# A change to a kernel

A Trainium2 kernel in Tile. Each change is traced through the code before it is run; then its result is given, and at the end why.

## The inputs

From the reference program:

~~~python
D_MODEL = 1024
BATCH = 1
SEQ = 1024
DEPTH = 2
DEC_BATCH = 1
DEC_SEQ = 64
PAST_LEN = 512
CHUNK = 64
N_MIXERS = 2
N_CONV_LAYERS = (DEPTH + 1) // 2
N_MLA_LAYERS = DEPTH // 2
CONV_WIDTH = 3
CONV_DIM = D_MODEL
N_HEADS = 16
QK_NOPE_DIM = 64
QK_ROPE_DIM = 32
V_HEAD_DIM = 64
QK_DIM = QK_NOPE_DIM + QK_ROPE_DIM
Q_LORA_RANK = 256
KV_LORA_RANK = 128
MLA_GATE_DIM = N_HEADS * V_HEAD_DIM
MLA_IN_DIM = Q_LORA_RANK + KV_LORA_RANK + QK_ROPE_DIM + MLA_GATE_DIM
ROPE_THETA = 10000.0
Q_BLOCK = 128
EPS = 1e-6
SM_SCALE = QK_DIM ** -0.5
NEG_INF = -1e30
kernel_name = "hybrid_shortconv_mla_stream_step"
_drawn_inputs = setup_inputs
def setup_inputs(seed: int = 0) -> dict:
    key = jax.random.key(seed)
    ks = jax.random.split(key, 20)
    f32 = jnp.float32
    def nrm(k, shape, scale):
        return jax.random.normal(k, shape, f32) * scale
    return {
        "x_prompt": nrm(ks[0], (BATCH, SEQ, D_MODEL), 1.0),
        "x_sample": nrm(ks[1], (DEC_BATCH, DEC_SEQ, D_MODEL), 1.0),
        "state_conv": nrm(ks[2], (N_CONV_LAYERS, DEC_BATCH, CONV_WIDTH - 1, CONV_DIM), 1.0),
        "cache_ckv": nrm(ks[3], (N_MLA_LAYERS, DEC_BATCH, PAST_LEN, KV_LORA_RANK), 1.0),
        "cache_krope": nrm(ks[4], (N_MLA_LAYERS, DEC_BATCH, PAST_LEN, QK_ROPE_DIM), 1.0),
        "norm_g": 1.0 + nrm(ks[5], (DEPTH, D_MODEL), 0.05),
        "final_norm_g": 1.0 + nrm(ks[6], (D_MODEL,), 0.05),
        "conv_w_in": nrm(ks[7], (N_CONV_LAYERS, D_MODEL, 4 * CONV_DIM), D_MODEL ** -0.5),
        "conv_w": nrm(ks[8], (N_CONV_LAYERS, CONV_WIDTH, CONV_DIM), CONV_WIDTH ** -0.5),
        "conv_w_out": nrm(ks[9], (N_CONV_LAYERS, CONV_DIM, D_MODEL), CONV_DIM ** -0.5),
        "mla_w_in": nrm(ks[10], (N_MLA_LAYERS, D_MODEL, MLA_IN_DIM), D_MODEL ** -0.5),
        "mla_q_norm_g": 1.0 + nrm(ks[11], (N_MLA_LAYERS, Q_LORA_RANK), 0.05),
        "mla_w_qb": nrm(ks[12], (N_MLA_LAYERS, Q_LORA_RANK, N_HEADS * QK_DIM), Q_LORA_RANK ** -0.5),
        "mla_kv_norm_g": 1.0 + nrm(ks[13], (N_MLA_LAYERS, KV_LORA_RANK), 0.05),
        "mla_w_kvb": nrm(ks[14], (N_MLA_LAYERS, KV_LORA_RANK, N_HEADS * (QK_NOPE_DIM + V_HEAD_DIM)), KV_LORA_RANK ** -0.5),
        "mla_w_out": nrm(ks[15], (N_MLA_LAYERS, MLA_GATE_DIM, D_MODEL), MLA_GATE_DIM ** -0.5),
    }
def setup_inputs(seed=0):
    import zlib
    import numpy as np
    out = dict(_drawn_inputs(seed))
    spreads = {}
    factors = {'cache_krope': 3.106, 'mla_q_norm_g': 8.0}
    for name, (base, spread) in spreads.items():
        noise = np.random.default_rng([zlib.crc32(name.encode()), seed]).standard_normal(out[name].shape)
        drawn = base * np.exp(spread * noise) if base else spread * noise
        out[name] = __import__('jax').numpy.asarray(drawn.astype(out[name].dtype))
    for name, factor in factors.items():
        out[name] = (out[name] * factor).astype(out[name].dtype)
    return out
~~~

## The kernel

This version passes the check below. Parts that the changes do not touch are left out, as marked.

~~~python
from contextlib import ExitStack
import numpy as np
import concourse.bass as bass
import concourse.tile as tile
from concourse import mybir
from concourse.masks import make_identity
from concourse._compat import with_exitstack
F32 = mybir.dt.float32
F32R = mybir.dt.float32r
I32 = mybir.dt.int32
AF = mybir.ActivationFunctionType
ALU = mybir.AluOpType
AX = mybir.AxisListType
PSUM = bass.MemoryType.PSUM
D = 1024
SEQ = 1024
DEC = 64
PAST = 512
T = SEQ + DEC
P = 128
KD = D // P
H = 16
NOPE, ROPE, VD = 64, 32, 64
QKD = NOPE + ROPE
QL, KVL = 256, 128
EPS = 1e-6
SM_SCALE = QKD ** -0.5
KEYS_S = PAST + DEC
CH = 64
NQT = SEQ // P
MASK_ROWS = SEQ // P
C_ST, C_CW, C_NG, C_FG, C_QG, C_KG = 0, 16, 40, 56, 64, 66
N_SMALL = 67
def r32(ap):
    return ap.bitcast(F32)
@with_exitstack
def kernel_body(ctx, tc, xT, small, w1, w2, w3, w3r, wpair, wqr, wv, wkT, w4,
# ... lines 38 to 40 left out
    V, A, G, PE, SP = nc.vector, nc.scalar, nc.gpsimd, nc.tensor, nc.sync
    x1_d = nc.dram_tensor("x1_scratch", (KD, P, T), F32, kind="Internal").ap()
    qr_d = nc.dram_tensor("qr_scratch", (2, H, ROPE, T), F32, kind="Internal").ap()
    const = ctx.enter_context(tc.tile_pool(name="const", bufs=1))
    pool_ps = [tc.alloc_tile_pool(name="ps_a", bufs=1, space=PSUM)]
    wp = [tc.alloc_tile_pool(name="wpool", bufs=1, side="right")]
    cnt = [0]
    def nm(s):
        cnt[0] += 1
        return f"{s}_{cnt[0]}"
    banks = {"g": 8}
    def gps(tag="g"):
        return pool_ps[0].tile([P, 512], F32, tag=tag, name=nm(tag), bufs=banks[tag])
    def sps():
        return pool_ps[0].tile([P, 1024], F32, tag="s", name=nm("s"), bufs=banks["s"])
    def new_psum(name, **tags):
        pool_ps[0].release()
        pool_ps[0] = tc.alloc_tile_pool(name=name, bufs=1, space=PSUM, reuse_waits="tile")
        banks.clear()
        banks.update(tags)
    sm = const.tile([P, N_SMALL + 2], F32, name="sm")
    SP.dma_start(out=sm[:, :N_SMALL], in_=small)
    ident = const.tile([P, P], F32, name="ident")
    make_identity(nc, ident)
    ones = const.tile([P, P], F32, name="ones")
    V.memset(ones, 1.0)
    gq = sm[:, N_SMALL:N_SMALL + 2]
    V.tensor_scalar_mul(gq, sm[:, C_QG:C_QG + 2], SM_SCALE)
    WN = [1024]
    def load_w(src, n, view=None, into=None, lo_engine=None):
        raw = wp[0].tile([P, WN[0]], F32, tag="wraw", name=nm("wraw"), bufs=3)
        if into is None:
            hi = wp[0].tile([P, WN[0]], F32R, tag="whi", name=nm("whi"), bufs=2)
            lo = wp[0].tile([P, WN[0]], F32R, tag="wlo", name=nm("wlo"), bufs=2)
        else:
            hi, lo = into
        dst = raw[:, :n] if view is None else view(raw[:, :n])
        SP.dma_start(out=dst, in_=src)
        A.copy(out=hi[:, :n], in_=raw[:, :n])
        (lo_engine or G).tensor_sub(lo[:, :n], raw[:, :n], r32(hi[:, :n]))
        return hi, lo
    def mm(ps, lhsT, rhs, start, stop):
        PE.matmul(ps, lhsT, rhs, start=start, stop=stop)
    def gemm(ps, wh, wl, xh, xl, nk):
        for k in range(nk):
            mm(ps, wh(k), xh(k), k == 0, False)
            mm(ps, wh(k), xl(k), False, False)
            mm(ps, wl(k), xh(k), False, k == nk - 1)
    def rstd(accs, out, n, width, tag="g"):
        offs = list(range(0, width - P, P)) + [width - P]
        nb = len(offs)
        p_ = gps(tag)
        for j, o in enumerate(offs):
            for i, acc in enumerate(accs):
                mm(p_[:, j:j + 1], acc[:, o:o + P], ones[:, 0:1], i == 0, i == len(accs) - 1)
        v, y, t = (const.tile([P, 9], F32, tag=k, name=nm(k), bufs=1)[:, :nb] for k in ("rsv", "rsy", "rst"))
        V.tensor_scalar(v, p_[:, :nb], 1.0 / n, EPS, op0=ALU.mult, op1=ALU.add)
        V.tensor_scalar(t.bitcast(I32), v.bitcast(I32), 1, None, op0=ALU.logical_shift_right)
        V.tensor_scalar(y.bitcast(I32), t.bitcast(I32), -1.0, float(0x5F3759DF), op0=ALU.mult, op1=ALU.add)
        for _ in range(3):
            V.tensor_mul(t, y, y)
            V.scalar_tensor_tensor(t, t, -0.5, v, op0=ALU.mult, op1=ALU.mult)
            V.scalar_tensor_tensor(y, t, 1.5, y, op0=ALU.add, op1=ALU.mult)
        return lambda: spread(y, offs, out, width, tag)
    def spread(y, offs, out, width, tag):
        nb = len(offs)
        for j0 in range(0, nb, 4):
            p_ = gps(tag)
            b0 = offs[j0]
            for j in range(j0, min(j0 + 4, nb)):
                dg = const.tile([P, P], F32, tag="dg", name=nm("dg"), bufs=2)
                V.tensor_scalar_mul(dg, ident, y[:, j:j + 1])
                o = offs[j] - b0
                mm(p_[:, o:o + P], ones, dg, True, True)
            b1 = min(b0 + 512, width)
            A.copy(out=out[:, b0:b1], in_=p_[:, :b1 - b0])
    CHK = [(0, 384), (384, 768), (768, T)]
    pX = tc.alloc_tile_pool(name="pX", bufs=1, side="right")
    XH = pX.tile([P, KD, T], F32R, name="XH")
    XL = pX.tile([P, KD, T], F32R, name="XL")
    p1 = tc.alloc_tile_pool(name="p1", bufs=1)
    YH = p1.tile([P, KD, T], F32R, name="YH")
    YL = p1.tile([P, KD, T], F32R, name="YL")
    rb = p1.tile([P, T], F32, name="rb")
    rb2 = p1.tile([P, T], F32, name="rb2")
    nconv = p1.tile([P, KD, 4], F32, name="nconv")
    def load_x(c):
        c0, c1 = CHK[c]
        n = c1 - c0
        for k in range(KD):
            s = p1.tile([P, 384], F32, tag="xst", name=nm("xst"), bufs=4)
# ... lines 132 to 137 left out
            else:
                q = p1.tile([P, 384], F32, tag="tA", name=nm("sq"), bufs=2)
                A.activation(out=q[:, :n], in_=s[:, :n], func=AF.Square)
                V.tensor_add(rb[:, c0:c1], rb[:, c0:c1], q[:, :n])
    def finish_x(c):
        c0, c1 = CHK[c]
        end = rstd([rb[:, c0:c1]], rb[:, c0:c1], D, c1 - c0)
        def rest():
            end()
            V.tensor_mul(rb2[:, c0:c1], rb[:, c0:c1], rb[:, c0:c1])
        return rest
    def conv_mm(c, W):
        c0, c1 = CHK[c]
        n = c1 - c0
        wh, wl = W
        ps_ = gps()
        gemm(ps_[:, :n],
             lambda k: wh[:, k * P:(k + 1) * P], lambda k: wl[:, k * P:(k + 1) * P],
             lambda k: XH[:, k, c0:c1], lambda k: XL[:, k, c0:c1], KD)
        return ps_
    def conv_evac(ct, u, zt, part, c, ps_):
        c0, c1 = CHK[c]
# ... lines 160 to 172 left out
        elif part == 3:
            z = p1.tile([P, 384], F32, tag="tZ", name=nm("z"), bufs=3)
# ... lines 175 to 178 left out
        else:
            z = zt[c]
            cv = p1.tile([P, 384], F32, tag="tC", name=nm("cv"), bufs=2)
# ... lines 182 to 192 left out
    PARTS = [1, 2, 3, 0]
    for ct in range(KD):
        u = p1.tile([P, SEQ + DEC + 4], F32, tag="u", name=nm("u"), bufs=2)
# ... lines 196 to 198 left out
        if ct == 0:
            W = {}
# ... lines 201 to 217 left out
        else:
            for part in PARTS:
                W = load_w(w1[ct][part], 1024)
                for c in range(3):
                    conv_evac(ct, u, zt, part, c, conv_mm(c, W))
    SP.dma_start(out=o_conv, in_=nconv.rearrange("p a b -> p (a b)"))
    acc1 = const.tile([P, T], F32, name="acc1")
    for dt in range(KD):
        wh, wl = load_w(w2[dt], 1024)
        xr = p1.tile([P, T + 4], F32, tag="u", name=nm("xr"), bufs=2)
        SP.dma_start(out=xr[:, :T], in_=xT[dt])
        g = sm[:, C_NG + 8 + dt:C_NG + 9 + dt]
        for c, (c0, c1) in enumerate(CHK):
# ... lines 231 to 240 left out
            else:
                q = p1.tile([P, 384], F32, tag="tA", name=nm("sq"), bufs=2)
                A.activation(out=q[:, :n], in_=xr[:, c0:c1], func=AF.Square)
                V.tensor_add(acc1[:, c0:c1], acc1[:, c0:c1], q[:, :n])
        SP.dma_start(out=x1_d[dt], in_=xr[:, :T])
    p1.release()
    new_psum("ps_b", z=2, g=2, s=2)
    ZQ, ZS = 1, (1, 1, 2, 1, 1, 1)
    pz = tc.alloc_tile_pool(name="pz", bufs=1, reuse_waits="tile")
    SZ = pz.tile([P, KD, T], F32, name="SZ")
    pq = tc.alloc_tile_pool(name="pq", bufs=1, reuse_waits="tile")
    QNH = pq.tile([P, 2, SEQ], F32R, name="QNH")
    QNL = pq.tile([P, 2, SEQ], F32R, name="QNL")
    CKH = pq.tile([P, SEQ], F32R, name="CKH")
    CKL = pq.tile([P, SEQ], F32R, name="CKL")
    KR = pq.tile([P, SEQ], F32R, name="KR")
    KR64 = slice(64, 96)
    p3 = tc.alloc_tile_pool(name="p3", bufs=1, reuse_waits="tile")
    QNS = p3.tile([P, 2, 2, DEC], F32R, name="QNS")
    CSH = p3.tile([P, KEYS_S], F32R, name="CSH")
    CSL = p3.tile([P, KEYS_S], F32R, name="CSL")
    CNH = p3.tile([P, 5, P], F32R, name="CNH")
    CNL = p3.tile([P, 5, P], F32R, name="CNL")
    KSR = p3.tile([96, KEYS_S], F32R, name="KSR")
    QSR = p3.tile([96, H, DEC], F32R, name="QSR")
    p3t = tc.alloc_tile_pool(name="p3t", bufs=1, reuse_waits="tile")
# ... lines 267 to 270 left out
    SP.dma_start(out=cosb, in_=cosT)
    SP.dma_start(out=sinb, in_=sinT)
    SHUF = [(i + 16) % 32 for i in range(32)]
    r1 = acc1
    def xg(ps, wh, wl, c0, c1):
        gemm(ps, lambda k: wh[:, k * P:(k + 1) * P], lambda k: wl[:, k * P:(k + 1) * P],
             lambda k: XH[:, k, c0:c1], lambda k: XL[:, k, c0:c1], KD)
    def split(hi, lo, src):
        A.copy(out=hi, in_=src)
        V.tensor_sub(lo, src, r32(hi))
    def z_stream():
        W = {0: load_w(w3[3], 1024)}
# ... lines 283 to 298 left out
    def Z(n):
        for _ in range(n):
            next(zs, None)
    end = rstd([acc1], r1, D, T)
    lat = {}
    def latent_mm(f, c):
        c0, c1 = CHK[c]
        if c == 0:
            lat[f] = load_w(w3[f], 1024)
        ps = gps("z")[:, :c1 - c0]
        xg(ps, *lat[f], c0, c1)
        return ps
    def latent_evac(f, c, ps):
        c0, c1 = CHK[c]
        V.tensor_mul(ql[f][:, c0:c1], ps, r1[:, c0:c1])
    held = [latent_mm(0, 0), latent_mm(0, 1)]
# ... lines 315 to 321 left out
    bq = p3t.tile([P, T], F32, name="bq")
    A.activation(out=aq, in_=ql[0], func=AF.Square)
    A.activation(out=bq, in_=ql[1], func=AF.Square)
    latent_evac(2, 0, latent_mm(2, 0))
    end = rstd([aq, bq], aq, QL, T)
# ... lines 327 to 332 left out
    A.activation(out=bq, in_=ql[2], func=AF.Square)
    wr = wp[0].tile([P, 1024], F32, tag="wraw", name="wr_raw", bufs=3)
    SP.dma_start(out=wr[:, :KD * ROPE], in_=w3r)
    wrs = wp[0].tile([P, 1024], F32R, tag="whi", name="wrs", bufs=2)
# ... lines 337 to 339 left out
    for c, (c0, c1) in enumerate(CHK):
        n = c1 - c0
        ps = gps("z")
# ... lines 343 to 345 left out
        t1 = p3t.tile([P, 512], F32, tag="qt1", name=nm("kt1"), bufs=2)[:ROPE]
        t2 = p3t.tile([P, 512], F32, tag="qt2", name=nm("kt2"), bufs=2)[:ROPE]
        A.copy(out=t1[:, :n], in_=ps[ROPE:2 * ROPE, :n])
# ... lines 349 to 357 left out
    end = rstd([bq], bq, KVL, T)
    SP.dma_start(out=o_kr, in_=kr)
    split(KR[0:32, :], KR[32:64, :], kr[:, :SEQ])
    def q_rope(g, c):
        c0, c1 = [(0, 512), (512, 1024), (1024, T)][c]
        n = c1 - c0
        if c != 1:
            raw = wp[0].tile([P, 1024], F32, tag="wraw", name=nm("wraw"), bufs=3)
            wh = p3t.tile([P, 256], F32R, tag="wqh", name=nm("wqh"), bufs=2)
            wl = p3t.tile([P, 256], F32R, tag="wql", name=nm("wql"), bufs=2)
# ... lines 368 to 370 left out
        wh, wl = lat["q"]
        ps = gps()
# ... lines 373 to 377 left out
        t1 = p3t.tile([P, 512], F32, tag="qt1", name=nm("qt1"), bufs=2)
        t2 = p3t.tile([P, 512], F32, tag="qt2", name=nm("qt2"), bufs=2)
# ... lines 380 to 383 left out
        qh = p3t.tile([P, 512], F32R, tag="qrh", name=nm("qrh"), bufs=2)
        qlo = p3t.tile([P, 512], F32R, tag="qrl", name=nm("qrl"), bufs=1)
        A.copy(out=qh[:, :n], in_=t1[:, :n])
# ... lines 387 to 392 left out
    for s, rows in ((0, slice(0, 32)), (1, slice(32, 64)), (0, slice(64, 96))):
        SP.dma_start(out=r32(QSR[rows]), in_=qr_d[s, :, :, SEQ:].rearrange("h r t -> r h t"))
# ... lines 395 to 397 left out
    SP.dma_start(out=o_ckv, in_=ql[2])
    SP.dma_start(out=kall[:, :PAST], in_=kropeT)
    V.tensor_copy(kall[:, PAST:], kr[:, SEQ:])
    A.copy(out=KSR[0:32, :], in_=kall)
    A.copy(out=KSR[32:64, :], in_=kall)
    V.tensor_sub(KSR[64:96, :], kall, r32(KSR[32:64, :]))
    craw = wp[0].tile([P, 1024], F32, tag="wraw", name="craw", bufs=3)
    SP.dma_start(out=craw[:, :PAST], in_=cacheT)
    SP.dma_start(out=craw[:, PAST:], in_=cacheN)
    A.copy(out=CSH[:, :PAST], in_=craw[:, :PAST])
    G.tensor_sub(CSL[:, :PAST], craw[:, :PAST], r32(CSH[:, :PAST]))
    cn3 = craw[:, PAST:].rearrange("p (j f) -> p j f", f=P)
    A.copy(out=CNH[:, 0:4, :], in_=cn3)
# ... lines 411 to 416 left out
    ps = gps()
    PE.transpose(out=ps[:DEC, :P], in_=ql[2][:, SEQ:], identity=ident)
    split(CNH[:DEC, 4, :], CNL[:DEC, 4, :], ps[:DEC, :P])
    p3t.release()
    pS = tc.alloc_tile_pool(name="pS", bufs=1, reuse_waits="tile")
    def softmax(S3, n, Pt, rows=P):
        st = const.tile([P, 4], F32, tag="st", name=nm("st"), bufs=4)
        V.tensor_reduce(out=st[:, 0:1], in_=S3, axis=AX.XY, op=ALU.max, negate=True)
        A.activation(out=Pt, in_=S3, func=AF.Exp, bias=st[:, 0:1], accum_out=st[:, 1:2])
        V.reciprocal(st[:, 2:3], st[:, 1:2])
        G.tensor_scalar(Pt, Pt, st[:, 2:3], 1.0, op0=ALU.mult, op1=ALU.mult)
    PSH = pS.tile([P, 5, 2 * P], F32R, name="PSH")
    PSL = pS.tile([P, 5, 2 * P], F32R, name="PSL")
    os_ = const.tile([P, 8, DEC], F32, name="os_")
    def add_halves(out, ps3):
        A.copy(out=out, in_=ps3[:, :, 1, :])
        V.tensor_add(out, ps3[:, :, 0, :], out)
    def sample_q(half):
        wh, wl = load_w(wpair[4 * half:4 * half + 4, :, 0:256].rearrange("h p f -> p h f"), 1024,
                        lambda t: t.rearrange("p (h f) -> p h f", f=256))
        ps = gps()
# ... lines 438 to 443 left out
        t = pS.tile([P, 4, DEC], F32, tag="qt", name=nm("qst"))
        add_halves(t, ps.rearrange("p (j a t) -> p j a t", a=2, t=DEC))
        QS = pS.tile([P, 4, 2, DEC], F32R, tag="QS", name=nm("QS"))
        split(QS[:, :, 0, :], QS[:, :, 1, :], t)
        return QS
    def sample_quarter(qd, QS):
        raw = wp[0].tile([P, 1024], F32, tag="wraw", name=nm("wraw"), bufs=3)
        wsh = pS.tile([P, 2, 256], F32R, tag="wsh", name=nm("wsh"))
        wsl = pS.tile([P, 2, 256], F32R, tag="wsl", name=nm("wsl"))
        raw = raw[:, :512].rearrange("p (a f) -> p a f", a=2)
        for a, src in enumerate((wkT, wv)):
            SP.dma_start(out=raw[:, a, :], in_=src[:, qd * 256:(qd + 1) * 256])
        A.copy(out=wsh, in_=raw)
# ... lines 457 to 467 left out
        t = pS.tile([P, 4, DEC], F32, tag="qt", name=nm("qat"))
# ... lines 469 to 471 left out
        QAH = pS.tile([P, 4, DEC], F32R, tag="qh", name=nm("QAH"))
        QAL = pS.tile([P, 4, DEC], F32R, tag="ql", name=nm("QAL"))
# ... lines 474 to 477 left out
        for g in range(2):
            S = sps()
# ... lines 480 to 489 left out
            Pt = pS.tile([P, KEYS_S], F32, tag="Ps", name=nm("Ps"), bufs=2)
# ... lines 491 to 493 left out
        for g in range(2):
# ... lines 495 to 499 left out
            tp = gps()
            PE.transpose(out=tp[:DEC, :P], in_=Pt[:, PAST:], identity=ident)
            split(PSH[:DEC, 4, g * P:(g + 1) * P], PSL[:DEC, 4, g * P:(g + 1) * P], tp[:DEC, :P])
            Z(ZS[3 + g])
        ps = gps()
        for j in range(5):
            r = slice(0, P if j < 4 else DEC)
            mm(ps[:, :256], CNH[r, j, :], PSH[r, j, :], j == 0, False)
            mm(ps[:, :256], CNH[r, j, :], PSL[r, j, :], False, False)
            mm(ps[:, :256], CNL[r, j, :], PSH[r, j, :], False, j == 4)
        OLH = pS.tile([P, 2 * P], F32R, tag="qh", name=nm("OLH"))
        OLL = pS.tile([P, 2 * P], F32R, tag="ql", name=nm("OLL"))
        split(OLH, OLL, ps[:, :256])
        Z(ZS[5])
        ps = gps()
        for j in range(2):
            o = ps[:, j * P:(j + 1) * P]
            mm(o, wvh[:, j * P:(j + 1) * P], OLH[:, j * P:(j + 1) * P], True, False)
            mm(o, wvh[:, j * P:(j + 1) * P], OLL[:, j * P:(j + 1) * P], False, False)
            mm(o, wvl[:, j * P:(j + 1) * P], OLH[:, j * P:(j + 1) * P], False, True)
        p4 = ps[:, :256].rearrange("p (j a t) -> p j a t", a=2, t=DEC)
        for a in range(2):
            rows = slice(64 * a, 64 * a + 64)
            A.copy(out=os_[rows, 2 * qd:2 * qd + 2, :], in_=p4[rows, :, a, :])
    for qd in range(4):
        if qd % 2 == 0:
            QS = sample_q(qd // 2)
        sample_quarter(qd, QS)
    pS.release()
    p3.release()
    NQ = 3
    QB, KB = {}, {}
    pk = tc.alloc_tile_pool(name="pk", bufs=1, reuse_waits="tile")
    for i in (0, 1):
        KB[i] = pk.tile([P, 2, SEQ], F32R, name=f"KB{i}")
        QB[i] = pk.tile([P, 2, SEQ], F32R, name=f"QB{i}")
    MR = slice(96, 96 + MASK_ROWS)
    def fixed_rows(i):
        mst = pk.tile([P, 2, 512], F32R, tag="stg", name=nm("mst"), bufs=2)
        m2 = r32(mst).rearrange("p a b -> p (a b)")
        SP.dma_start(out=m2[0:MASK_ROWS], in_=qmask)
        SP.dma_start(out=m2[32:32 + MASK_ROWS], in_=kmask)
        V.tensor_copy(QB[i][MR, 0, :], m2[0:MASK_ROWS])
        V.tensor_copy(KB[i][MR, 0, :], m2[32:32 + MASK_ROWS])
        V.tensor_copy(KB[i][KR64, 0, :], r32(KR[0:32, :]))
        V.tensor_copy(KB[i][KR64, 1, :], r32(KR[32:64, :]))
    for i in (0, 1):
        fixed_rows(i)
    def gen_qk(hp):
        wh, wl = load_w(wpair[hp], 384)
        for j in range(2):
            h = 2 * hp + j
            for s in range(2):
                SP.dma_start(out=r32(QB[h % NQ][KR64, s, :]), in_=qr_d[s, h, :, :SEQ])
        def step(kind, c):
            cs = slice(c * 512, (c + 1) * 512)
            ps = gps()
            if kind == "k":
                gemm(ps, lambda k: wh[:, 256:384], lambda k: wl[:, 256:384],
                     lambda k: CKH[:, cs], lambda k: CKL[:, cs], 1)
            else:
                gemm(ps, lambda k: wh[:, k * P:(k + 1) * P], lambda k: wl[:, k * P:(k + 1) * P],
                     lambda k: QNH[:, k, cs], lambda k: QNL[:, k, cs], 2)
            stg = pk.tile([P, 2, 512], F32R, tag="stg", name=nm("stg"), bufs=2)
            split(stg[:, 0, :], stg[:, 1, :], ps)
            for j in range(2):
                dst = (KB if kind == "k" else QB)[(2 * hp + j) % NQ]
                SP.dma_start(out=r32(dst[0:64, :, cs]), in_=r32(stg[64 * j:64 * j + 64]))
        return [lambda kind=kind, c=c: step(kind, c) for c in range(2) for kind in "kq"]
    for f in gen_qk(0):
        f()
        Z(2)
    Z(99)
    for f in range(KD):
        A.activation(out=SZ[:, f, :], in_=SZ[:, f, :], func=AF.Silu)
        G.tensor_mul(SZ[:, f, SEQ:], SZ[:, f, SEQ:], os_[:, f, :])
    new_psum("ps_c", g=4, s=2)
    pX.release()
    wp[0].release()
    WN[0] = 384
    wp[0] = tc.alloc_tile_pool(name="wpool2", bufs=1, side="right", reuse_waits="tile")
    pk2 = tc.alloc_tile_pool(name="pk2", bufs=1, side="right", reuse_waits="tile")
    KB[2] = pk2.tile([P, 2, SEQ], F32R, name="KB2")
    QB[2] = pk2.tile([P, 2, SEQ], F32R, name="QB2")
    fixed_rows(2)
    pa = tc.alloc_tile_pool(name="pa", bufs=1, reuse_waits="tile")
    def gen_v(qd):
        VB = [pa.tile([P, NQT, 2, P], F32R, tag="VB", name=nm("VB"), bufs=3) for _ in range(2)]
        wh, wl = load_w(wv[:, qd * 256:(qd + 1) * 256], 256)
        def step(j2):
            ps = gps()
            for jj in range(2):
                j = 2 * j2 + jj
                o = ps[:, jj * 256:(jj + 1) * 256]
                ks = slice(j * P, (j + 1) * P)
                mm(o, CKH[:, ks], wh[:, :256], True, False)
                mm(o, CKH[:, ks], wl[:, :256], False, False)
                mm(o, CKL[:, ks], wh[:, :256], False, True)
            src = ps.rearrange("p (j h v) -> p j h v", j=2, v=VD)
            for a in range(2):
                vb = VB[a][:, 2 * j2:2 * j2 + 2]
                split(vb[:, :, :, 0:VD], vb[:, :, :, VD:P], src[:, :, 2 * a:2 * a + 2, :])
        return VB, [lambda j2=j2: step(j2) for j2 in range(NQT // 2)]
    VBS = {}
    def front(h, i):
        qb, kb = QB[h % NQ], KB[h % NQ]
        n = P * (i + 1)
        if n <= 512:
            nb, w, S = 1, n, gps()
        else:
            nb, w, S = 2, n // 2, sps()
        qs = slice(i * P, (i + 1) * P)
        for b in range(nb):
            o = S[:, b * 512:b * 512 + w]
            ks = slice(b * w, (b + 1) * w)
            mm(o, qb[0:104, 0, qs], kb[0:104, 0, ks], True, False)
            mm(o, qb[0:96, 0, qs], kb[0:96, 1, ks], False, False)
            mm(o, qb[0:96, 1, qs], kb[0:96, 0, ks], False, True)
        if nb == 1:
            Pt = pa.tile([P, 512], F32, tag="Ph", name=nm("Ph"), bufs=2)
            S3 = S[:, None, :w]
        else:
            Pt = pa.tile([P, SEQ], F32, tag="Pt", name=nm("Pt"), bufs=2)
            S3 = S.rearrange("p (b n) -> p b n", b=2)[:, :, :w]
        softmax(S3, w, Pt[:, :n])
        return Pt
    PP = {}
    def back(h, i, Pt):
        pr, sub = i // 2, i % 2
        if (h, pr) not in PP:
            t, nb = PTAG[pr]
            PP[h, pr] = [pa.tile([P, nb, 256], F32R, tag=x + t, name=nm(x), bufs=1) for x in ("PH", "PL")]
            last = False
        else:
            last = True
        PH, PL = PP[h, pr]
        for j0 in range(0, i + 1, 4):
            m = min(4, i + 1 - j0)
            tp = gps()
            for j in range(m):
                PE.transpose(out=tp[:, j * P:(j + 1) * P], in_=Pt[:, (j0 + j) * P:(j0 + j + 1) * P], identity=ident)
            split(PH[:, j0:j0 + m, sub * P:(sub + 1) * P], PL[:, j0:j0 + m, sub * P:(sub + 1) * P],
                  tp[:, :m * P].rearrange("p (j q) -> p j q", q=P))
        return (lambda: pv(h, pr)) if last else None
    def pv(h, pr):
        PH, PL = PP[h, pr]
        nj = 2 * pr + 2
        hp = h // 2
        vb = VBS[h // 4][hp % 2]
        ps = gps()
        for j in range(nj):
            c0 = P if j == nj - 1 else 0
            lhsT = vb[:, j, h % 2, :]
            mm(ps[:, c0:256], lhsT, PH[:, j, c0:], j == 0, False)
            mm(ps[:, c0:256], lhsT, PL[:, j, c0:], False, j == nj - 1)
        ot = pa.tile([P, 256], F32, tag="ot", name=nm("ot"), bufs=2)
        ol = pa.tile([P, 256], F32, tag="ol", name=nm("ol"), bufs=2)
        rows = slice(64 * (h % 2), 64 * (h % 2) + 64)
        A.copy(out=ol[0:64], in_=ps[64:128, :256])
        V.tensor_add(ot[rows], ps[0:64, :256], ol[0:64])
        cs = slice(pr * 256, (pr + 1) * 256)
        G.tensor_mul(SZ[rows, hp, cs], SZ[rows, hp, cs], ot[rows])
    ORDER = [0, 6, 1, 7, 4, 2, 5, 3]
    SKEW, PVD = 3, 1
    PTAG = {0: ("a", 6), 2: ("a", 6), 1: ("b", 8), 3: ("b", 8)}
    steps = [(h, i) for h in range(H) for i in ORDER]
    VBS[0], todo = gen_v(0)
    pend, late = [], []
    for n, (h, i) in enumerate(steps):
        if n % 8 == 0:
            if h % 2 and h + 1 < H:
                todo += gen_qk((h + 1) // 2)
            if h % 4 == 2 and h + 2 < H:
                VBS[h // 4 + 1], st = gen_v(h // 4 + 1)
                todo += st
        pend.append((h, i, front(h, i)))
        if len(pend) > SKEW:
            late.append(back(*pend.pop(0)))
            if len(late) > PVD:
                f = late.pop(0)
                if f:
                    f()
        if todo:
            todo.pop(0)()
    for p_ in pend:
        late.append(back(*p_))
    for f in late:
        if f:
            f()
    pa.release()
    pk.release()
    pq.release()
    pk2.release()
    wp[0].release()
    new_psum("ps_d", g=8)
    WN[0] = 1024
    wp[0] = tc.alloc_tile_pool(name="wpool3", bufs=1, side="right", reuse_waits="tile")
    pr_ = tc.alloc_tile_pool(name="po_r", bufs=1, side="right", reuse_waits="tile")
    po = tc.alloc_tile_pool(name="po", bufs=1, reuse_waits="tile")
    GRP = [[(0, 416), (416, 832)], [(832, T)]]
    OS = {}
    for grp in GRP:
        for c0, c1 in grp:
            for k in range(KD):
                pool = pr_ if c0 == 0 else po
                oh = pool.tile([P, c1 - c0], F32R, name=f"OH{c0}_{k}")
                ol = pool.tile([P, c1 - c0], F32R, name=f"OL{c0}_{k}")
                split(oh, ol, SZ[:, k, c0:c1])
                OS[c0, k] = oh, ol
    X2 = po.tile([P, KD, 832], F32, name="X2")
    fins = []
    def finish(x2, c0, c1, a0, sq):
        n = c1 - c0
        rf = po.tile([P, 416], F32, tag="rf", name=nm("rf"), bufs=2)
        end = rstd([acc1[:, c0:c1], sq], rf[:, :n], D, n)
        yield
        yield
        end()
        for dt in range(KD):
            (G if dt % 3 == 2 and c1 == T else V).tensor_mul(x2[:, dt, a0:a0 + n], x2[:, dt, a0:a0 + n], rf[:, :n])
            (A if dt % 2 and c1 == T else SP).dma_start(out=o_y[dt][:, c0:c1], in_=x2[:, dt, a0:a0 + n])
            if dt == 3:
                yield
    def advance():
        if fins and next(fins[0], 0) == 0:
            fins.pop(0)
    for gi, grp in enumerate(GRP):
        b0, b1 = grp[0][0], grp[-1][1]
        x2 = X2 if gi == 0 else po.tile([P, KD, 256], F32, name="X2b")
        for dt in range(KD):
            wh, wl = load_w(w4[dt], 1024, lo_engine=V if gi and dt % 2 else G)
            x1 = po.tile([P, 832], F32, tag="x1", name=nm("x1"), bufs=2)
            SP.dma_start(out=x1[:, :b1 - b0], in_=x1_d[dt][:, b0:b1])
            for c0, c1 in grp:
                n = c1 - c0
                a0, a1 = c0 - b0, c1 - b0
                ps = gps()
                gemm(ps[:, :n],
                     lambda k: wh[:, k * P:(k + 1) * P], lambda k: wl[:, k * P:(k + 1) * P],
                     lambda k: OS[c0, k][0], lambda k: OS[c0, k][1], KD)
                xs = x2[:, dt, a0:a1]
                V.tensor_add(xs, ps[:, :n], x1[:, a0:a1])
                if dt == 0:
                    A.activation(out=acc1[:, c0:c1], in_=xs, func=AF.Square)
                else:
                    q = po.tile([P, 416], F32, tag="sq", name=nm("sq"), bufs=3)
                    A.activation(out=q[:, :n], in_=xs, func=AF.Square)
                    if dt < KD - 1:
                        V.tensor_add(acc1[:, c0:c1], acc1[:, c0:c1], q[:, :n])
                    else:
                        fins.append(finish(x2, c0, c1, a0, q[:, :n]))
                A.activation(out=xs, in_=xs, func=AF.Copy, scale=sm[:, C_FG + dt:C_FG + dt + 1])
            advance()
    while fins:
        advance()
    po.release()
    pr_.release()
    wp[0].release()
    pz.release()
    pool_ps[0].release()
_OUTS = [((KD, P, T), "float32"), ((P, KD * 4), "float32"), ((P, T), "float32"), ((ROPE, T), "float32")]
def _tiles(w, nf):
    k, f = w.shape
    return np.ascontiguousarray(w.reshape(k // P, P, f // nf, nf).transpose(2, 1, 0, 3)).reshape(f // nf, P, (k // P) * nf)
def _constants():
    inv = (1.0 / (10000.0 ** (np.arange(0, ROPE, 2, dtype=np.float32) / np.float32(ROPE)))).astype(np.float32)
    pos = np.concatenate([np.arange(SEQ), PAST + np.arange(DEC)]).astype(np.float32)
    ang = pos[:, None] * inv[None, :]
    cos, sin = np.cos(ang).astype(np.float32).T, np.sin(ang).astype(np.float32).T
    cosT = np.tile(np.concatenate([cos, cos], 0), (4, 1))
    sinT = np.tile(np.concatenate([-sin, sin], 0), (4, 1))
    chunk = np.arange(SEQ) // CH
    rows = np.arange(MASK_ROWS)[:, None]
    qmask = np.where(chunk[None, :] == 2 * rows, -1e30, 0.0).astype(np.float32)
    kmask = np.where(chunk[None, :] == 2 * rows + 1, 1.0, 0.0).astype(np.float32)
    return np.ascontiguousarray(cosT), np.ascontiguousarray(sinT), qmask, kmask
def kernel(**inputs):
# ... lines 777 to 788 left out
    ], axis=0)
# ... lines 790 to 799 left out
    wpair = np.concatenate([wqn, wk], axis=2)
    wqr = wqb[..., NOPE:].reshape(2, P, 4, P).transpose(1, 2, 0, 3).reshape(P, 1024)
    wv = wkvb[..., NOPE:].reshape(P, 1024)
# ... lines 803 to 812 left out
    arrays, args = {}, []
    for name, v in ins.items():
        v = np.ascontiguousarray(v)
        arrays[f"in_{name}"] = v
        args.append(nc.dram_tensor(f"in_{name}", v.shape, mybir.dt.from_np(v.dtype), kind="ExternalInput").ap())
    for i, (shape, dtype) in enumerate(_OUTS):
        args.append(nc.dram_tensor(f"out_{i}", shape, mybir.dt.from_np(np.dtype(dtype)), kind="ExternalOutput").ap())
# ... lines 820 to 833 left out
~~~

## The check

Each version is built for the chip and then run in the instruction-level simulator with its race detector on. The run must end, and the outputs must be finite and agree with the reference within bounds. A version can fail by a data race, a semaphore race, a deadlock, NaN or inf, wrong values, a read of memory that it has not written, or a refusal by the build. The simulator fills memory that was never written with NaN and refuses most reads of bytes that still belong to an earlier tile. Tile gives a tile its slot at its first write; tiles of one tag take their slots in the order in which the code first writes them, while other ready work may be reordered; a deadlock over slots is found when the kernel is built. The race detector takes semaphore waits and drains, with what follows from them, as order. Queue order serves between TensorE's matmuls and transposes, except in the row-tile case below; on another engine it does not order a compute instruction's write after an earlier compute instruction's read, whatever the distance. It also counts as data races, when nothing orders them, two engines on one PSUM bank and 32-partition quadrant, reads included; two matmuls from different row tiles of one tiling mode into one bank and quadrant; and two Pool instructions in which different Q7 cores both read or both write the same 16 partitions, the cores being counted from each operand's start partition. A wait on an engine's compute instruction covers its earlier compute instructions. Most reads of SBUF or PSUM bytes last written under another tensor's name are refused, padding included.

## Change 1, to the kernel above

~~~diff
--- before.py
+++ after.py
@@ -1,3 +1,4 @@
+import heapq
 from contextlib import ExitStack
 import numpy as np
 import concourse.bass as bass
@@ -33,6 +34,151 @@
 N_SMALL = 67
 def r32(ap):
     return ap.bitcast(F32)
+PLAN = dict(even=[7, 0, 6, 1, 4, 2, 3, 5], odd=[2, 1, 0, 6, 3, 4, 7, 5], last=[1, 5, 3, 4, 7, 0, 2, 6], T=1.9, PV=1.1,
+            qk0=-0.7, qks=2.0, v0=6.7, vs=1.2, v00=4.0)
+def _halves(i):
+    n = P * (i + 1)
+    return (1, n) if n <= 512 else (2, n // 2)
+def _attention_steps(plan):
+    steps = []
+    def add(name, eng, ns, deps, rank, take=(), free=()):
+        steps.append((name, eng, ns, deps, take, free, rank))
+    rank = {(h, i): 8 * h + k for h in range(H)
+            for k, i in enumerate(plan["last" if h == H - 1 else "odd" if h % 2 else "even"])}
+    groups = {i: [(j, min(4, i + 1 - j)) for j in range(0, i + 1, 4)] for i in range(NQT)}
+    for qd in range(4):
+        b = 8 * (4 * qd - 2) + plan["v0"] if qd else plan["v00"]
+        key = ("v", qd)
+        done = [("PV", h, pr) for h in (4 * qd - 4, 4 * qd - 3) for pr in range(4)] if qd else []
+        add(("WD", key), "DMA", 2500, done[:1], b - 8)
+        add(("WH", key), "A", 307, [("WD", key)], b - 2 if qd else -9, ["w"])
+        add(("WL", key), "G", 687, [("WH", key)], b - 2 if qd else -9)
+        for j2 in range(4):
+            r = b + j2 * plan["vs"]
+            add(("VV", qd, j2), "PE", 654, [("WL", key)] + done, r, [1], ["w"] if j2 == 3 else [])
+            for a in range(2):
+                add(("VH", qd, j2, a), "A", 264, [("VV", qd, j2)], r)
+                add(("VL", qd, j2, a), "V", 335, [("VH", qd, j2, a)], r, [], [("VV", qd, j2)] if a else [])
+    for hp in range(1, H // 2):
+        b = 8 * (2 * hp - 1) + plan["qk0"]
+        key = ("qk", hp)
+        past = [("S", 2 * hp - 2, i) for i in range(NQT)]
+        add(("WD", key), "DMA", 2500, past[:1], b - 8)
+        add(("WH", key), "A", 413, [("WD", key)], b - 2, ["w"])
+        add(("WL", key), "G", 956, [("WH", key)], b - 2)
+        add(("QR", hp), "DMA", 3000, past, b)
+        for q, kc in enumerate([("k", 0), ("q", 0), ("k", 1), ("q", 1)]):
+            r = b + q * plan["qks"]
+            k = (hp,) + kc
+            add(("QK",) + k, "PE", 1290 if kc[0] == "q" else 645, [("WL", key)], r, [1], ["w"] if q == 3 else [])
+            add(("QH",) + k, "A", 478, [("QK",) + k], r, ["stg"])
+            add(("QL",) + k, "V", 602, [("QH",) + k], r, [], [("QK",) + k])
+            add(("QP",) + k, "DMA", 2500, [("QL",) + k] + past, r, [], ["stg"])
+    for (h, i), r in rank.items():
+        n = P * (i + 1)
+        nb, w = _halves(i)
+        hi = (h, i)
+        big = nb == 2
+        need = [("QP", h // 2) + kc for kc in (("k", 0), ("q", 0), ("k", 1), ("q", 1))] + [("QR", h // 2)] if h > 1 else []
+        add(("S",) + hi, "PE", 3 * nb * (max(53, w / 2.4) + 2), need, r, [nb])
+        add(("M",) + hi, "V", 65 + n / 0.96, [("S",) + hi], r)
+        add(("E",) + hi, "A", 238 + n / 1.2, [("M",) + hi], r, ["Pt" if big else "Ph"], [("S",) + hi])
+        add(("R",) + hi, "V", 75, [("E",) + hi], r)
+        add(("N",) + hi, "G", 244 + n / 1.2, [("R",) + hi], r)
+        pr = i // 2
+        first, tag = r < rank[h, i ^ 1], "P" + str(pr % 2)
+        for j, m in groups[i]:
+            g = (h, i, j, m)
+            last = j == groups[i][-1][0]
+            add(("T",) + g, "PE", 109 * m, [("N",) + hi], r + plan["T"], [1], ["Pt" if big else "Ph"] if last else [])
+            x = i if first else i ^ 1
+            need = [("T",) + g] + [("H", h, x) + groups[x][0]] * (j > 0 or not first)
+            add(("H",) + g, "A", 51 + P * m / 1.2, need, r + plan["T"], [tag] if first and j == 0 else [])
+            add(("L",) + g, "V", 69 + P * m / 0.96, [("H",) + g], r + plan["T"], [], [("T",) + g])
+        if not first:
+            nj = 2 * pr + 2
+            p = (h, pr)
+            need = [("L", h, x) + g for x in (i, i ^ 1) for g in groups[x]]
+            need += [("VL", h // 4, j2, h // 2 % 2) for j2 in range(4)]
+            add(("PV",) + p, "PE", 214 * nj - 107, need, r + plan["PV"], [1], [tag])
+            add(("OC",) + p, "A", 264, [("PV",) + p], r + plan["PV"], ["o"])
+            add(("OA",) + p, "V", 335, [("OC",) + p], r + plan["PV"], [], [("PV",) + p])
+            add(("OG",) + p, "G", 687, [("OA",) + p], r + plan["PV"], [], ["o"])
+    return steps
+def _attention_plan(plan=PLAN, times=None):
+    steps = {s[0]: s for s in _attention_steps(plan)}
+    banks, owned = [0, 0, 0, 0], {}
+    free = dict(Pt=2, Ph=2, P0=1, P1=1, stg=2, w=2, o=2)
+    after, left, ready_at = {n: [] for n in steps}, {}, {}
+    for n, s in steps.items():
+        left[n], ready_at[n] = len(s[3]), 0.0
+        for d in s[3]:
+            after[d].append(n)
+    queue = {e: [] for e in ("PE", "V", "A", "G", "DMA")}
+    busy = dict.fromkeys(queue, 0.0)
+    busy["A"] = 3000.0
+    order, freed, serial = [], [], {n: k for k, n in enumerate(steps)}
+    wake = [0.0]
+    def bank(size):
+        for state in (1, 2, 0) if size == 1 else (0,):
+            if state in banks:
+                return 2 * banks.index(state) + (state == 1)
+    def takes(n):
+        return all(bank(b) is not None if isinstance(b, int) else free[b] for b in steps[n][4])
+    def enqueue(n):
+        heapq.heappush(queue[steps[n][1]], (steps[n][6], serial[n], n))
+        heapq.heappush(wake, ready_at[n])
+    for n in steps:
+        if left[n] == 0:
+            enqueue(n)
+    while wake:
+        t = heapq.heappop(wake)
+        while freed and freed[0][0] <= t:
+            b = heapq.heappop(freed)[2]
+            if b in owned:
+                i, size = owned[b]
+                banks[i // 2] &= ~(3 if size == 2 else 1 << i % 2)
+            else:
+                free[b] += 1
+        for e, q in queue.items():
+            if busy[e] > t:
+                continue
+            held = []
+            while q:
+                item = heapq.heappop(q)
+                n = item[2]
+                _, _, ns, _, take, give, _ = steps[n]
+                if ready_at[n] > t or not takes(n):
+                    held.append(item)
+                    continue
+                for b in take:
+                    if isinstance(b, int):
+                        i = bank(b)
+                        owned[n] = i, b
+                        banks[i // 2] |= 3 if b == 2 else 1 << i % 2
+                    else:
+                        free[b] -= 1
+                order.append(n)
+                if times is not None:
+                    times[n] = t
+                end = t + ns
+                heapq.heappush(wake, end)
+                for b in give:
+                    heapq.heappush(freed, (end + 150, len(order), b))
+                    heapq.heappush(wake, end + 150)
+                for m in after[n]:
+                    lag = 0 if steps[m][1] == e else 200 if e == "PE" else 140
+                    ready_at[m] = max(ready_at[m], end + lag)
+                    left[m] -= 1
+                    if left[m] == 0:
+                        enqueue(m)
+                if e != "DMA":
+                    busy[e] = end
+                    break
+            for item in held:
+                heapq.heappush(q, item)
+    assert len(order) == len(steps)
+    return order, {n: i for n, (i, size) in owned.items()}
 @with_exitstack
 def kernel_body(ctx, tc, xT, small, w1, w2, w3, w3r, wpair, wqr, wv, wkT, w4,
                        cacheT, cacheN, kropeT, cosT, sinT, qmask, kmask,
@@ -573,119 +719,165 @@
     for f in range(KD):
         A.activation(out=SZ[:, f, :], in_=SZ[:, f, :], func=AF.Silu)
         G.tensor_mul(SZ[:, f, SEQ:], SZ[:, f, SEQ:], os_[:, f, :])
-    new_psum("ps_c", g=4, s=2)
+    new_psum("ps_c")
+    PS = pool_ps[0].tile([P, 8, 512], F32, name="PS")
     pX.release()
     wp[0].release()
-    WN[0] = 384
     wp[0] = tc.alloc_tile_pool(name="wpool2", bufs=1, side="right", reuse_waits="tile")
     pk2 = tc.alloc_tile_pool(name="pk2", bufs=1, side="right", reuse_waits="tile")
     KB[2] = pk2.tile([P, 2, SEQ], F32R, name="KB2")
     QB[2] = pk2.tile([P, 2, SEQ], F32R, name="QB2")
     fixed_rows(2)
     pa = tc.alloc_tile_pool(name="pa", bufs=1, reuse_waits="tile")
-    def gen_v(qd):
-        VB = [pa.tile([P, NQT, 2, P], F32R, tag="VB", name=nm("VB"), bufs=3) for _ in range(2)]
-        wh, wl = load_w(wv[:, qd * 256:(qd + 1) * 256], 256)
-        def step(j2):
-            ps = gps()
-            for jj in range(2):
-                j = 2 * j2 + jj
-                o = ps[:, jj * 256:(jj + 1) * 256]
-                ks = slice(j * P, (j + 1) * P)
-                mm(o, CKH[:, ks], wh[:, :256], True, False)
-                mm(o, CKH[:, ks], wl[:, :256], False, False)
-                mm(o, CKL[:, ks], wh[:, :256], False, True)
-            src = ps.rearrange("p (j h v) -> p j h v", j=2, v=VD)
-            for a in range(2):
-                vb = VB[a][:, 2 * j2:2 * j2 + 2]
-                split(vb[:, :, :, 0:VD], vb[:, :, :, VD:P], src[:, :, 2 * a:2 * a + 2, :])
-        return VB, [lambda j2=j2: step(j2) for j2 in range(NQT // 2)]
-    VBS = {}
-    def front(h, i):
+    order, banks_of = _attention_plan()
+    def bank(*name, n=1):
+        i = banks_of[name]
+        return PS[:, i:i + n, :].rearrange("p b n -> p (b n)")
+    PTAG = {0: ("a", 6), 2: ("a", 6), 1: ("b", 8), 3: ("b", 8)}
+    pin = tc.keep_in_program_order
+    TL = {}
+    def pmm(ps, lhsT, rhs, start, stop):
+        pin(PE.matmul(ps, lhsT, rhs, start=start, stop=stop))
+    def a_scores(h, i):
         qb, kb = QB[h % NQ], KB[h % NQ]
-        n = P * (i + 1)
-        if n <= 512:
-            nb, w, S = 1, n, gps()
-        else:
-            nb, w, S = 2, n // 2, sps()
+        nb, w = _halves(i)
+        S = bank("S", h, i, n=nb)
         qs = slice(i * P, (i + 1) * P)
         for b in range(nb):
             o = S[:, b * 512:b * 512 + w]
             ks = slice(b * w, (b + 1) * w)
-            mm(o, qb[0:104, 0, qs], kb[0:104, 0, ks], True, False)
-            mm(o, qb[0:96, 0, qs], kb[0:96, 1, ks], False, False)
-            mm(o, qb[0:96, 1, qs], kb[0:96, 0, ks], False, True)
-        if nb == 1:
+            pmm(o, qb[0:104, 0, qs], kb[0:104, 0, ks], True, False)
+            pmm(o, qb[0:96, 0, qs], kb[0:96, 1, ks], False, False)
+            pmm(o, qb[0:96, 1, qs], kb[0:96, 0, ks], False, True)
+        TL["S", h, i] = S.rearrange("p (b n) -> p b n", b=nb)[:, :, :w]
+    def a_max(h, i):
+        TL["st", h, i] = st = const.tile([P, 4], F32, tag="st8", name=nm("st"), bufs=8)
+        pin(V.tensor_reduce(out=st[:, 0:1], in_=TL["S", h, i], axis=AX.XY, op=ALU.max, negate=True))
+    def a_exp(h, i):
+        st = TL["st", h, i]
+        if i < 4:
             Pt = pa.tile([P, 512], F32, tag="Ph", name=nm("Ph"), bufs=2)
-            S3 = S[:, None, :w]
         else:
             Pt = pa.tile([P, SEQ], F32, tag="Pt", name=nm("Pt"), bufs=2)
-            S3 = S.rearrange("p (b n) -> p b n", b=2)[:, :, :w]
-        softmax(S3, w, Pt[:, :n])
-        return Pt
-    PP = {}
-    def back(h, i, Pt):
-        pr, sub = i // 2, i % 2
-        if (h, pr) not in PP:
-            t, nb = PTAG[pr]
-            PP[h, pr] = [pa.tile([P, nb, 256], F32R, tag=x + t, name=nm(x), bufs=1) for x in ("PH", "PL")]
-            last = False
-        else:
-            last = True
-        PH, PL = PP[h, pr]
-        for j0 in range(0, i + 1, 4):
-            m = min(4, i + 1 - j0)
-            tp = gps()
-            for j in range(m):
-                PE.transpose(out=tp[:, j * P:(j + 1) * P], in_=Pt[:, (j0 + j) * P:(j0 + j + 1) * P], identity=ident)
-            split(PH[:, j0:j0 + m, sub * P:(sub + 1) * P], PL[:, j0:j0 + m, sub * P:(sub + 1) * P],
-                  tp[:, :m * P].rearrange("p (j q) -> p j q", q=P))
-        return (lambda: pv(h, pr)) if last else None
-    def pv(h, pr):
-        PH, PL = PP[h, pr]
+        TL["P", h, i] = Pt = Pt[:, :P * (i + 1)]
+        pin(A.activation(out=Pt, in_=TL.pop(("S", h, i)), func=AF.Exp, bias=st[:, 0:1], accum_out=st[:, 1:2]))
+    def a_recip(h, i):
+        st = TL["st", h, i]
+        pin(V.reciprocal(st[:, 2:3], st[:, 1:2]))
+    def a_norm(h, i):
+        Pt, st = TL["P", h, i], TL.pop(("st", h, i))
+        pin(G.tensor_scalar(Pt, Pt, st[:, 2:3], 1.0, op0=ALU.mult, op1=ALU.mult))
+    def a_transpose(h, i, j0, m):
+        TL["T", h, i, j0] = tp = bank("T", h, i, j0, m)
+        for j in range(m):
+            pin(PE.transpose(out=tp[:, j * P:(j + 1) * P], in_=TL["P", h, i][:, (j0 + j) * P:(j0 + j + 1) * P],
+                             identity=ident))
+    def a_parts(h, i, j0, m):
+        k, sub = ("PV", h, i // 2), i % 2
+        if k not in TL:
+            t, nb = PTAG[i // 2]
+            TL[k] = [pa.tile([P, nb, 256], F32R, tag=x + t, name=nm(x), bufs=1) for x in ("PH", "PL")]
+        return [x[:, j0:j0 + m, sub * P:(sub + 1) * P] for x in TL[k]] + [
+            TL["T", h, i, j0][:, :m * P].rearrange("p (j q) -> p j q", q=P)]
+    def a_hi(*a):
+        hi, lo, src = a_parts(*a)
+        pin(A.copy(out=hi, in_=src))
+    def a_lo(*a):
+        hi, lo, src = a_parts(*a)
+        pin(V.tensor_sub(lo, src, r32(hi)))
+    def a_pv(h, pr):
+        PH, PL = TL.pop(("PV", h, pr))
         nj = 2 * pr + 2
-        hp = h // 2
-        vb = VBS[h // 4][hp % 2]
-        ps = gps()
+        vb = TL["VB", h // 4][h // 2 % 2]
+        TL["O", h, pr] = ps = bank("PV", h, pr)
         for j in range(nj):
             c0 = P if j == nj - 1 else 0
-            lhsT = vb[:, j, h % 2, :]
-            mm(ps[:, c0:256], lhsT, PH[:, j, c0:], j == 0, False)
-            mm(ps[:, c0:256], lhsT, PL[:, j, c0:], False, j == nj - 1)
-        ot = pa.tile([P, 256], F32, tag="ot", name=nm("ot"), bufs=2)
-        ol = pa.tile([P, 256], F32, tag="ol", name=nm("ol"), bufs=2)
+            pmm(ps[:, c0:256], vb[:, j, h % 2, :], PH[:, j, c0:], j == 0, False)
+            pmm(ps[:, c0:256], vb[:, j, h % 2, :], PL[:, j, c0:], False, j == nj - 1)
+    def a_out_copy(h, pr):
+        TL["ol", h, pr] = ol = pa.tile([P, 256], F32, tag="ol", name=nm("ol"), bufs=2)
+        pin(A.copy(out=ol[0:64], in_=TL["O", h, pr][64:128, :256]))
+    def a_out_add(h, pr):
         rows = slice(64 * (h % 2), 64 * (h % 2) + 64)
-        A.copy(out=ol[0:64], in_=ps[64:128, :256])
-        V.tensor_add(ot[rows], ps[0:64, :256], ol[0:64])
-        cs = slice(pr * 256, (pr + 1) * 256)
-        G.tensor_mul(SZ[rows, hp, cs], SZ[rows, hp, cs], ot[rows])
-    ORDER = [0, 6, 1, 7, 4, 2, 5, 3]
-    SKEW, PVD = 3, 1
-    PTAG = {0: ("a", 6), 2: ("a", 6), 1: ("b", 8), 3: ("b", 8)}
-    steps = [(h, i) for h in range(H) for i in ORDER]
-    VBS[0], todo = gen_v(0)
-    pend, late = [], []
-    for n, (h, i) in enumerate(steps):
-        if n % 8 == 0:
-            if h % 2 and h + 1 < H:
-                todo += gen_qk((h + 1) // 2)
-            if h % 4 == 2 and h + 2 < H:
-                VBS[h // 4 + 1], st = gen_v(h // 4 + 1)
-                todo += st
-        pend.append((h, i, front(h, i)))
-        if len(pend) > SKEW:
-            late.append(back(*pend.pop(0)))
-            if len(late) > PVD:
-                f = late.pop(0)
-                if f:
-                    f()
-        if todo:
-            todo.pop(0)()
-    for p_ in pend:
-        late.append(back(*p_))
-    for f in late:
-        if f:
-            f()
+        TL["ot", h, pr] = ot = pa.tile([P, 256], F32, tag="ot", name=nm("ot"), bufs=2)
+        pin(V.tensor_add(ot[rows], TL.pop(("O", h, pr))[0:64, :256], TL.pop(("ol", h, pr))[0:64]))
+    def a_gate(h, pr):
+        rows = slice(64 * (h % 2), 64 * (h % 2) + 64)
+        sz = SZ[rows, h // 2, pr * 256:(pr + 1) * 256]
+        pin(G.tensor_mul(sz, sz, TL.pop(("ot", h, pr))[rows]))
+    def a_w_load(key, src, n):
+        TL["raw", key] = raw = wp[0].tile([P, 384], F32, tag="wraw", name=nm("wraw"), bufs=3)
+        SP.dma_start(out=raw[:, :n], in_=src)
+    def a_w_hi(key, n):
+        TL["w", key] = [wp[0].tile([P, 384], F32R, tag=x, name=nm(x), bufs=2) for x in ("whi", "wlo")]
+        pin(A.copy(out=TL["w", key][0][:, :n], in_=TL["raw", key][:, :n]))
+    def a_w_lo(key, n):
+        hi, lo = TL["w", key]
+        pin(G.tensor_sub(lo[:, :n], TL.pop(("raw", key))[:, :n], r32(hi[:, :n])))
+    def a_rope_rows(hp):
+        for h in (2 * hp, 2 * hp + 1):
+            for s in range(2):
+                SP.dma_start(out=r32(QB[h % NQ][KR64, s, :]), in_=qr_d[s, h, :, :SEQ])
+    def a_qk(hp, kind, c):
+        wh, wl = TL["w", ("qk", hp)]
+        cs = slice(c * 512, (c + 1) * 512)
+        TL["qk", hp, kind, c] = ps = bank("QK", hp, kind, c)
+        if kind == "k":
+            trip = [(wh[:, 256:384], CKH[:, cs]), (wl[:, 256:384], CKH[:, cs]), (wh[:, 256:384], CKL[:, cs])]
+        else:
+            trip = []
+            for k in range(2):
+                ws = slice(k * P, (k + 1) * P)
+                trip += [(wh[:, ws], QNH[:, k, cs]), (wl[:, ws], QNH[:, k, cs]), (wh[:, ws], QNL[:, k, cs])]
+        for n_, (lhsT, rhs) in enumerate(trip):
+            pmm(ps, lhsT, rhs, n_ == 0, n_ == len(trip) - 1)
+    def a_qk_hi(*k):
+        TL["stg", k] = stg = pk.tile([P, 2, 512], F32R, tag="stg", name=nm("stg"), bufs=2)
+        pin(A.copy(out=stg[:, 0, :], in_=TL[("qk",) + k]))
+    def a_qk_lo(*k):
+        stg = TL["stg", k]
+        pin(V.tensor_sub(stg[:, 1, :], TL.pop(("qk",) + k), r32(stg[:, 0, :])))
+    def a_qk_place(hp, kind, c):
+        stg = TL.pop(("stg", (hp, kind, c)))
+        for j in range(2):
+            dst = (KB if kind == "k" else QB)[(2 * hp + j) % NQ]
+            SP.dma_start(out=r32(dst[0:64, :, c * 512:(c + 1) * 512]), in_=r32(stg[64 * j:64 * j + 64]))
+    def a_v(qd, j2):
+        wh, wl = TL["w", ("v", qd)]
+        TL["v", qd, j2] = ps = bank("VV", qd, j2)
+        for jj in range(2):
+            j = 2 * j2 + jj
+            o = ps[:, jj * 256:(jj + 1) * 256]
+            ks = slice(j * P, (j + 1) * P)
+            pmm(o, CKH[:, ks], wh[:, :256], True, False)
+            pmm(o, CKH[:, ks], wl[:, :256], False, False)
+            pmm(o, CKL[:, ks], wh[:, :256], False, True)
+    def v_parts(qd, j2, a):
+        if ("VB", qd) not in TL:
+            TL["VB", qd] = [None, None]
+        if TL["VB", qd][a] is None:
+            TL["VB", qd][a] = pa.tile([P, NQT, 2, P], F32R, tag="VB", name=nm("VB"), bufs=3)
+        vb = TL["VB", qd][a][:, 2 * j2:2 * j2 + 2]
+        src = TL["v", qd, j2].rearrange("p (j h v) -> p j h v", j=2, v=VD)
+        return vb[:, :, :, 0:VD], vb[:, :, :, VD:P], src[:, :, 2 * a:2 * a + 2, :]
+    def a_v_hi(*k):
+        hi, lo, src = v_parts(*k)
+        pin(A.copy(out=hi, in_=src))
+    def a_v_lo(*k):
+        hi, lo, src = v_parts(*k)
+        pin(V.tensor_sub(lo, src, r32(hi)))
+    act = dict(S=a_scores, M=a_max, E=a_exp, R=a_recip, N=a_norm, T=a_transpose, H=a_hi, L=a_lo,
+               PV=a_pv, OC=a_out_copy, OA=a_out_add, OG=a_gate,
+               WD=a_w_load, WH=a_w_hi, WL=a_w_lo, QR=a_rope_rows, QK=a_qk, QH=a_qk_hi, QL=a_qk_lo, QP=a_qk_place,
+               VV=a_v, VH=a_v_hi, VL=a_v_lo)
+    for name in order:
+        kind, args = name[0], name[1:]
+        if kind == "WD":
+            key = args[0]
+            args = (key, wpair[key[1]], 384) if key[0] == "qk" else (key, wv[:, key[1] * 256:(key[1] + 1) * 256], 256)
+        elif kind in ("WH", "WL"):
+            args = (args[0], 384 if args[0][0] == "qk" else 256)
+        act[kind](*args)
     pa.release()
     pk.release()
     pq.release()
~~~

### Trace

1. Hunks in order.
   - `import heapq`.
   - New `PLAN`, `_halves`, `_attention_steps`, `_attention_plan`: a host-side list scheduler giving an emission order and a PSUM bank per step.
   - `new_psum("ps_c")` loses its tags; one tile `PS` [128, 8, 512] fp32 takes all 8 banks. `WN[0] = 384` goes.
   - `gen_v`, `front`, `back`, `pv` and their loop become `a_*` functions, run in `order` and wrapped in `pin`. The softmax statistics tag becomes `st8`, bufs=8. Tags Ph, Pt, PHa/PLa, PHb/PLb, VB, ol, ot, stg, wraw, whi, wlo keep their counts.

2. PSUM space. `PS` is 8·512·4 = 16 KiB per partition, all of PSUM. Do later lines call `gps` or `sps` against the emptied `banks`? Every attention matmul takes `bank(...)`, and `new_psum("ps_d", g=8)` refills the dict before the final phase. `load_w` is not called between, and the weight tiles are now [P, 384] explicitly, so the missing `WN[0] = 384` changes nothing. Closed.

3. Bank arithmetic. For size 1, state 1 (low half taken) returns 2·index+1, state 2 returns 2·index, and state 0 returns 2·index. Size 2 takes state 0 only, so a large score tile gets an aligned pair. Example on an empty set: (0,7) gets banks 0-1, (0,0) gets 2, (0,6) gets 4-5, (0,1) gets 3, (0,4) gets 6-7. Index 0 is tested by `is not None`, so bank 0 counts as available. Widths: i=4 gives n=640, w=320; i=7 gives w=512; each half fits one bank.

4. Can a bank be reissued before its last reader is emitted? S is freed by E, which follows M; T by L after H; PV by OA after OC; QK by QL after QH. VV is freed by VL with a=1. Equal rank and serial order put VH a=0 before VH a=1, and VL a=0 becomes ready first, so all four reads precede the free. The emission order therefore puts each new writer after the old readers. Within one tensor the framework orders any same-bank pair on two engines. That covers A reading for VH a=1 beside V reading for VL a=0, the pairing the Trainium skill's PSUM page names as a collision even when both only read. Closed.

5. Accumulation bits. The second `a_v` group in a bank begins with start=True after the first has finished. The Trainium skill's PSUM page says first_mm clears bits and not data, so the finished columns survive. `a_qk` reorders the three products but starts only at n_=0. `a_pv` starts over columns 0:256 at j=0, and its last block touches 128:256 after that. Values are unchanged up to rounding.

6. KB/QB reuse, three buffers. For hp=1, heads 2 and 3 write buffers 2 and 0; `past` lists all S of head 0. For hp=2, heads 4 and 5 write buffers 1 and 2, last used by heads 1 and 2, while `past` names head 2 only. Can S of head 1 be emitted later? A small S may pass a large one when only single banks are free, but large ones keep rank order, and a free pair also serves a small one. All S of head 1 precede the last large S of head 2. The same holds for hp=7. S for h>1 needs four QP and QR. Closed.

7. VB, three slots. VB[0] uses slots 0 and 1, VB[1][0] slot 2, and VB[1][1] slot 0, last read by heads 0 and 1, all of whose PV precede VV(1). For qd=2 the first tile wants slot 1, read by heads 2 and 3; VV waits for PV of heads 4 and 5, which rank later. qd=3 repeats this. PV also lists the VL of its own half for all four j2, so no unwritten V block is read.

8. P, PH/PL, o, w, stg. Pt and Ph are taken at E and given back at the last T group, which equal rank and serial place after group 0. PH/PL are taken at the first H of the pair; other H of the pair depend on it, and PV waits for both L sets. For pr=3, PV reads j=0..7; the last block uses columns 128:256 only, written by i=7. OC takes `o`, OG returns it. `w` returns with the last QK or VV, rank-ordered behind its siblings. For `wraw`, which the plan does not count, at most a few loads are open (v1 after PV(0,0), qk2 after S(2,0)), and each WL frees one.

9. `st8` is uncounted too. It lives from M to N. Could nine be live, so that M waits on V ahead of the R that would release the slot? Scores with M but no E hold banks: around the even-to-odd boundary 3,5,2,1,0,6 use 1+2+1+1+1+2 = 8 banks, six tiles. Tiles past E but before N are at most four by Pt and Ph, though N costs about as much as E and follows directly, so one or two is usual. With the usual one or two that gives about eight, and QK, VV, T and PV also take banks. R shares M's rank and precedes later M once ready. No ninth tile is shown, but the bound is not strict.

10. Can the planner itself jam, with S holding all banks, E waiting on Pt, and T waiting for a bank? Start: A is busy to 3000, E7 ends near 4100, N7 near 5400, and T7 is ready near 5500 with rank 1.9. E6 releases its pair near 5600, and S5 has rank 7, so T7 precedes it. VV banks drain without Pt. A jam would trip `assert len(order) == len(steps)`; the first trips do not show one. The full deterministic run cannot be completed by hand.

11. Operands. The tensor_reduce, Exp with accum_out, and reciprocal use the former shapes; S stays 3-D and Pt 2-D. Pool reads and writes Pt, SBUF weights, SZ and ot only, never PSUM. `a_gate` uses the same rows for both operands, and even and odd heads touch disjoint halves. The added SBUF is a few small statistics tiles. DMAs are unpinned, but their slot and data dependences remain. The Trainium skill does not say what `keep_in_program_order` does; its name is consistent with an emission order that is already topological.

12. Forecast. No certain fault appears. The riskiest access is the reuse of `PS` banks within one tensor, closed by the give entries of the plan (S on E, T on L, PV on OA) and same-bank ordering. Residual risk is a deadlock over the uncounted `st8` slots or in the pinned order. A pass is the likelier outcome.

Verdict before the run: it passes the check (chance of passing: 77 in 100).

### Result

The version passed the check.

## Why change 1 passed

A near version deadlocked:

~~~text
DeadlockException: Deadlock detected!
Tile PH_740_6476 (needed by I-6478, InstTensorCopy from kernel.py::782) is waiting for a slot of tag 'PHa' of pool 'pa' (bufs=1); all of that tag's slots are held by PH_731_6416.
Tile wraw_888_7489 (needed by I-7490, InstDMACopy from kernel.py::811) is waiting for a slot of tag 'wraw' of pool 'wpool2' (bufs=3); all of that tag's slots are held by wraw_749_6553, wraw_787_6779, wraw_862_7315.
If the tiles on a line above must be live at the same time, raise bufs= for their tag or give some of them another tag.
  line 1013, in kernel: with tile.TileContext(nc) as tc:
~~~

From that version to this one (the hunks that bear on the fault; 8 others are left out):

~~~diff
--- before.py
+++ after.py
@@ -92,5 +92,7 @@
             last = j == groups[i][-1][0]
             add(("T",) + g, "PE", 109 * m, [("N",) + hi], r + plan["T"], [1], ["Pt" if big else "Ph"] if last else [])
-            add(("H",) + g, "A", 51 + P * m / 1.2, [("T",) + g], r + plan["T"], [tag] if first and j == 0 else [])
+            x = i if first else i ^ 1
+            need = [("T",) + g] + [("H", h, x) + groups[x][0]] * (j > 0 or not first)
+            add(("H",) + g, "A", 51 + P * m / 1.2, need, r + plan["T"], [tag] if first and j == 0 else [])
             add(("L",) + g, "V", 69 + P * m / 0.96, [("H",) + g], r + plan["T"], [], [("T",) + g])
         if not first:
~~~

The easiest place to break is the first write of a `PH`/`PL` pair. `a_parts` allocates it for whichever `a_hi` runs first (`if k not in TL`), with `bufs=1` per tag. Pairs 0 and 2 share tag `a`. The plan counts the tag only on the step carrying `[tag] if first and j == 0 else []`, so that step must be emitted first.

In the near version H needed only `[("T",) + g]`. A sibling block, or a later column group, could therefore be emitted first, allocating the pair without taking `P0`, even while the other pair still held it. The message fits: `PH_740`, needed by an `InstTensorCopy`, waits for `PHa`, held by `PH_731`. Likely the pinned copy sits on A ahead of a copy that `PH_731`'s PV needs; the message names no such instruction. The three `wraw` holders carry later numbers than `PH_740`, so their A copies likely queue behind it.

This version adds `[("H", h, x) + groups[x][0]] * (j > 0 or not first)`, so the counted step always comes first, and PV returns the tag. The rule comes from the code (allocation at emission, pinned order) and from the message's one-slot wait. The removal of that line alone was not run.

On a chip. No chip run of this version is shown, and a pass in the simulator leaves that open.

The trace in hindsight. The forecast was right. Step 8 decided it: "other H of the pair depend on it" is the line the near version lacked. Step 12 instead named PS bank reuse as riskiest.

Step 10 is false. "E7 ends near 4100": `WH` of v0, rank -9, is ready at 2640 and takes A first for 307, at the planner's first event past 3000 (3116, when M of (0,1) becomes ready), so E7 ends near 4514. "N7 near 5400" is at least 5966, "T7 is ready near 5500" at least 6106, and "E6 releases its pair near 5600" is 5994, before T7 is ready; so its reason for T7 preceding S5 falls.

Step 9 rested on a guess at usual occupancy. The build and run settle that neither `st8` nor the planner jams here. Step 11's "only" leaves out `st`, which `a_norm` reads on Pool; it too lies in SBUF, so nothing follows from the slip.

To carry over. When a host-side planner counts slots but the tile is allocated by whichever emitted step comes first, check that a dependency forces the counted step to be emitted before every sibling that could allocate it.
